# A change to a kernel

A Trainium2 kernel in raw Bass. Each change is traced through the code before it is run; then its result is given, and at the end why.

## The inputs

From the reference program:

~~~python
D_MODEL = 1024
BATCH = 1
SEQ = 512
DEPTH = 1
DEC_BATCH = 1
DEC_SEQ = 32
PAST_LEN = 512
CHUNK = 64
HEAD_DIM = 64
N_HEADS = D_MODEL // HEAD_DIM
N_KV_HEADS = 4
GROUP = N_HEADS // N_KV_HEADS
WINDOW = 128
N_BUCKETS = 32
MAX_DISTANCE = 128
CONV_WIDTH = 3
D_CONV = D_MODEL
N_GROUPS = 8
EXPERTS_PER_GROUP = 8
N_EXPERTS = N_GROUPS * EXPERTS_PER_GROUP
TOP_K_IN_GROUP = 2
D_EXPERT = 512
EXPERT_BLOCK = 128
RMS_EPS = 1e-6
Q_COLS = N_HEADS * HEAD_DIM
KV_COLS = N_KV_HEADS * HEAD_DIM
COL_SIZES = (Q_COLS, KV_COLS, KV_COLS, D_CONV, D_CONV, D_CONV, D_MODEL, D_MODEL)
SPLIT_POINTS = tuple(int(v) for v in np.cumsum(COL_SIZES)[:-1])
IN_COLS = sum(COL_SIZES)
kernel_name = "hybrid_swa_shortconv_hiermoe_stream_step"
_drawn_inputs = setup_inputs
def setup_inputs(seed: int = 0) -> dict:
    key = jax.random.key(seed)
    ks = jax.random.split(key, 26)
    f32 = jnp.float32
    L = DEPTH
    rows = min(WINDOW, PAST_LEN)
    def nrm(k, shape, scale):
        return jax.random.normal(k, shape, f32) * scale
    return {
        "x_prompt": nrm(ks[0], (BATCH, SEQ, D_MODEL), 1.0),
        "x_sample": nrm(ks[1], (DEC_BATCH, DEC_SEQ, D_MODEL), 1.0),
        "state_attn_k": nrm(ks[2], (L, DEC_BATCH, rows, N_KV_HEADS, HEAD_DIM), 1.0),
        "state_attn_v": nrm(ks[3], (L, DEC_BATCH, rows, N_KV_HEADS, HEAD_DIM), 1.0),
        "state_conv": nrm(ks[4], (L, DEC_BATCH, CONV_WIDTH - 1, D_CONV), 1.0),
        "c_prompt": nrm(ks[5], (BATCH, D_MODEL), 1.0),
        "c_sample": nrm(ks[6], (DEC_BATCH, D_MODEL), 1.0),
        "rel_bias": nrm(ks[7], (N_BUCKETS, N_HEADS), 0.5),
        "w_ada": nrm(ks[8], (L, D_MODEL, 6 * D_MODEL), D_MODEL ** -0.5),
        "b_ada": nrm(ks[9], (L, 6 * D_MODEL), 0.02),
        "norm1_w": 1.0 + nrm(ks[10], (L, D_MODEL), 0.05),
        "w_in": nrm(ks[11], (L, D_MODEL, IN_COLS), D_MODEL ** -0.5),
        "q_norm_w": 1.0 + nrm(ks[12], (L, HEAD_DIM), 0.05),
        "k_norm_w": 1.0 + nrm(ks[13], (L, HEAD_DIM), 0.05),
        "attn_sinks": nrm(ks[14], (L, N_HEADS), 1.0),
        "conv_w": nrm(ks[15], (L, CONV_WIDTH, D_CONV), CONV_WIDTH ** -0.5),
        "w_out": nrm(ks[16], (L, D_MODEL, D_MODEL), D_MODEL ** -0.5),
        "norm2_w": 1.0 + nrm(ks[17], (L, D_MODEL), 0.05),
        "w_router_group": nrm(ks[18], (L, D_MODEL, N_GROUPS), D_MODEL ** -0.5),
        "b_router_group": nrm(ks[19], (L, N_GROUPS), 0.01),
        "w_router_expert": nrm(ks[20], (L, N_GROUPS, D_MODEL, EXPERTS_PER_GROUP), D_MODEL ** -0.5),
        "b_router_expert": nrm(ks[21], (L, N_GROUPS, EXPERTS_PER_GROUP), 0.01),
        "w_gate": nrm(ks[22], (L, N_EXPERTS, D_MODEL, D_EXPERT), D_MODEL ** -0.5),
        "w_up": nrm(ks[23], (L, N_EXPERTS, D_MODEL, D_EXPERT), D_MODEL ** -0.5),
        "w_down": nrm(ks[24], (L, N_EXPERTS, D_EXPERT, D_MODEL), D_EXPERT ** -0.5),
    }
def setup_inputs(seed=0):
    import zlib
    import numpy as np
    out = dict(_drawn_inputs(seed))
    spreads = {}
    factors = {'q_norm_w': 8.0, 'attn_sinks': 15.204, 'b_router_group': 8.0, 'b_router_expert': 5.416}
    for name, (base, spread) in spreads.items():
        noise = np.random.default_rng([zlib.crc32(name.encode()), seed]).standard_normal(out[name].shape)
        drawn = base * np.exp(spread * noise) if base else spread * noise
        out[name] = jnp.asarray(drawn.astype(out[name].dtype))
    for name, factor in factors.items():
        out[name] = (out[name] * factor).astype(out[name].dtype)
    return out
~~~

## The kernel

This version passes the check below. Parts that the changes do not touch are left out, as marked.

~~~python
from contextlib import ExitStack
import concourse.bass as bass
from concourse import mybir
F32 = mybir.dt.float32
F32R = mybir.dt.float32r
BF16 = mybir.dt.bfloat16
F16 = mybir.dt.float16
U32 = mybir.dt.uint32
I32 = mybir.dt.int32
ALU = mybir.AluOpType
ACT = mybir.ActivationFunctionType
AX = mybir.AxisListType
P = 128
D = 1024
# ... lines 15 to 18 left out
HD = 64
# ... lines 20 to 23 left out
NE = NG * EPG
# ... lines 25 to 33 left out
C_Q, C_K, C_V, C_B = 0, NH * HD, (NH + NKV) * HD, (NH + 2 * NKV) * HD
# ... lines 35 to 39 left out
FIRST = 1
NSING = NE // 2
NDOUB = 17
NBLK = NSING + NDOUB
NBODY = NSING // 2
OOB = 2048.0
HOLE = 41
NLEAD = 4
ORDER = (0, 1, 4, 2, 3)
O_EXP, O_SING, O_DOUB = 0, NE + NDOUB, NE + NDOUB + NSING + 1
O_SUM = O_DOUB + NDOUB + 1
O_N = O_SUM + 2
# ... lines 52 to 54 left out
        self.eng, self.sem, self.base, self.n = eng, sem, 0, 0
# ... lines 56 to 65 left out
def encoder_step(nc, ins, outs):
    g = ins
    y_p, y_s, nk_p, nv_p, ncv_p, nk_s, nv_s, ncv_s = outs
    with ExitStack() as ctx:
# ... lines 70 to 80 left out
        def sem(name):
            return ctx.enter_context(nc.semaphore(name))
# ... lines 83 to 90 left out
        wkv_hi, w_hi4, h_hi, w_lo4, w_lo2, w_hi2 = rounded("ws", [KV_HI, W_HI, H_HI, W_LO, W_LO2, W_HI2])
        ws = sb("ws", [P, 6, 4096])
        wflat = ws[:, :, :].rearrange("p s n -> p (s n)")
# ... lines 94 to 106 left out
        kvcur = sb("kvcur", [P, SEQ + WIN + DEC + 6 * HD])
# ... lines 108 to 110 left out
        oinfo = sb("oinfo", [1, O_N], I32)
# ... lines 112 to 167 left out
        mtmp = region(o + 11 * D, D)
# ... lines 169 to 182 left out
        iota64 = early(NE)
# ... lines 184 to 196 left out
        shift_e = region(o + 12 * D + 960, NE)
# ... lines 198 to 202 left out
        step = short(NE)
# ... lines 204 to 207 left out
        cmpe = hid_at[:, 0:NE]
        full = hid_at[:, NE:NE + NSING]
        down_home = Home(region(o + 15 * D, DE))
        sd = down_home(2 * NE)
        ends = down_home(2 * NE)
        iota128 = down_home(P)
        bedges = down_home(NBLK)
        stab, icol, expc, nsing = (down_home(1) for _ in range(4))
        oddi, odd = down_home(1).bitcast(U32), down_home(1)
# ... lines 217 to 223 stand in the diff
        dest = last_home(2 * NTT)
        desti = last_home(2 * NTT).bitcast(U32)
        dblk = last_home(2 * NTT).bitcast(U32)
        drow = last_home(2 * NTT).bitcast(U32)
        val = last_home(2 * NTT)
        obuf = last_home(O_N)
        row_home = Home(region(o + 9 * D, D))
        rowhot = row_home(NTT * P).bitcast(F16).rearrange("p (i n) -> p i n", i=2 * NTT)
# ... lines 232 to 252 left out
        ps = ctx.enter_context(nc.psum_tensor("ps", [P, 8, 512], F32))
        w_in = g["w_in"][0].rearrange("(k p) c -> p k c", p=P)
        w_ada = g["w_ada"][0].rearrange("(k p) c -> p k c", p=P)
        w_out = g["w_out"][0].rearrange("(k p) c -> p k c", p=P)
# ... lines 257 to 259 left out
        mats = (wge, wue, wde)
        wi = [ws[:, 4 + i // 4, (i % 4) * 1024:(i % 4) * 1024 + 1024].rearrange("p (k n) -> p k n", k=KT8)
              for i in range(6)]
        def tiles(ap, n):
            return [ap[:, 1024 * i:1024 * i + 1024].rearrange("p (k n) -> p k n", k=KT8) for i in range(n)]
        wi_hi = tiles(w_hi4, 4) + tiles(w_hi2, 2)
        wi_lo = tiles(w_lo4, 4) + tiles(w_lo2, 2)
        wk_lo = w_hi2.rearrange("p (k n) -> p k n", k=KT8)
        wk = ws[:, 5, 2048:4096].rearrange("p (k n) -> p k n", k=KT8)
# ... lines 269 to 275 stand in the diff
            return ps[:, 2 * buf:2 * buf + 2, 0:HALF]
        def halves(ap):
            return ap.rearrange("p (h n) -> p h n", h=2)
        rows_ld, state_ld, misc_ld = sem("rows_ld"), sem("state_ld"), sem("misc_ld")
        tile_ld = [sem(f"tile_ld{t}") for t in range(NTT)]
# ... lines 281 to 287 stand in the diff
        biasrow_st, ada_st = sem("biasrow_st"), sem("ada_st")
        h2_st = [sem(f"h2_st{i}") for i in range(2)]
        out_st, kout_st = sem("out_st"), sem("kout_st")
        kdup_st = sem("kdup_st")
        const_rdy, zero_rdy = sem("const_rdy"), sem("zero_rdy")
        setup_mm, fm_rdy, cpad_rdy, brow_rdy, pastT_rdy = (sem(n) for n in ("setup_mm", "fm_rdy", "cpad_rdy", "brow_rdy", "pastT_rdy"))
        ada_mm = sem("ada_mm")
        modrow_rdy, modT_mm, ab_rdy = sem("modrow_rdy"), sem("modT_mm"), sem("ab_rdy")
# ... lines 296 to 303 left out
        oT_used, ada_evac, qn_rdy, s_mm, ttr_done = (sem(n) for n in ("oT_used", "ada_evac", "qn_rdy", "s_mm", "ttr_done"))
        exp_rdy, pn_rdy, pT_mm, pT_rdy, pv_mm = (sem(n) for n in ("exp_rdy", "pn_rdy", "pT_mm", "pT_rdy", "pv_mm"))
        kcur_rdy = sem("kcur_rdy")
        merged_rdy = sem("merged_rdy")
        mix_mm, mix_used, x1_rdy, sq2_rdy, xq_rdy, x1s_ld, x1_ld = (sem(n) for n in ("mix_mm", "mix_used", "x1_rdy", "sq2_rdy", "xq_rdy", "x1s_ld", "x1_ld"))
        h2_rdy, h2T_mm, h2T_rdy, rt_mm = (sem(n) for n in ("h2_rdy", "h2T_mm", "h2T_rdy", "rt_mm"))
        top_rdy, exps_rdy, wts_rdy = (sem(n) for n in ("top_rdy", "exps_rdy", "wts_rdy"))
        route_cst, M_rdy, cum_mm, dest_rdy = (sem(n) for n in ("route_cst", "M_rdy", "cum_mm", "dest_rdy"))
# ... lines 312 to 318 stand in the diff
                                                   "y_mid", "y_dve", "y_free", "y_st"))
        fin_rdy = sem("fin_rdy")
        act_ch, dve_ch, pool_ch, pool_ch2 = (sem(n) for n in ("act_ch", "dve_ch", "pool_ch", "pool_ch2"))
        block = ctx.enter_context(nc.Block())
        def hold(eng):
            held_at[0] += 1
            at = held_at[0] - 1
            cell = held[:, at:at + 1] if at < 64 else misc[:, 1122 + at:1123 + at]
# ... lines 327 to 345 left out
        def low_part(eng, t, k):
            c = token_cols(t)
            return eng.tensor_tensor(hT_lo[:, k, c], hT[:, k, c], hT_hi[:, k, c].bitcast(F32), ALU.subtract)
# ... lines 349 to 351 left out
        def _(sp):
# ... lines 353 to 362 left out
            sp.dma_start(wo_at[0].rearrange("p (k n) -> p k n", n=D), w_out[:, 0:3, :]).then_inc(wo_ld, 16)
# ... lines 364 to 366 left out
            for a in range(2):
                sp.wait_ge(kn_rdy, a + 1)
                for h in range(2):
                    sp.dma_start(kTd[HD * (1 - h):HD * (1 - h) + HD, 2 * a + h, :],
                                 kTd[HD * h:HD * h + HD, 2 * a + h, :]).then_inc(kdup_st, 16)
            sp.wait_ge(v_rdy, NTT)
            sp.dma_start(nv_p[0, 0].rearrange("s h d -> s (h d)"), vT[:, 3, :]).then_inc(out_st, 16)
            sp.dma_start(nv_s[0, 0, WIN - DEC:WIN].rearrange("s h d -> s (h d)"), vT[0:DEC, 5, :]).then_inc(out_st, 16)
            with sp.Fori(0, NJ - 1) as j:
                for i in range(6):
                    sp.wait_ge(proj_mm, 2 + 6 * j + i + 1)
                    sp.dma_start(wi[i], w_in[:, :, bass.ds(WI_COL[i] + P + P * j, P)]).then_inc(wi_ld[i], 16)
                    if i == 1:
                        sp.wait_ge(ada_mm, j + 5)
# ... lines 381 to 394 stand in the diff
            for q in range(4):
                sp.dma_start(xq[32 * q:32 * q + 32, :], g["x_sample"][0, :, 256 * q:256 * q + 256]).then_inc(mods_ld, 16)
                sp.dma_start(g1q[32 * q:32 * q + 32, :], bass.AP(mod_dram, 8 * D + 256 * q, [[0, 32], [1, 256]])).then_inc(mods_ld, 16)
            for dst, part in ((a2bc, 4), (b2bc, 3)):
                sp.dma_start(dst[0:DEC, 1, :], bass.AP(mod_dram, (6 + part) * D, [[0, DEC], [1, D]])).then_inc(mods_ld, 16)
            for s in range(2):
                sp.dma_start(g2bc[:, s, :], bass.AP(mod_dram, (6 * s + 5) * D, [[0, P], [1, D]])).then_inc(mods_ld, 16)
            for s in (2, 5):
                sp.dma_start(ws[:, s, :], mats[s // 2][FIRST + s % 2]).then_inc(slot_ld[s], 16)
            sp.wait_ge(xq_rdy, 1)
# ... lines 405 to 418 stand in the diff
                return sp.value_load(oinfo[0:1, bass.ds(at, 1)], min_val=0, max_val=most)
            def load_single(blk):
                of = [expert(2 * blk + e) for e in range(2)]
                chunks = flag(blk + O_SING, 2)
                def half_loads(halves):
                    for s in range(6):
                        if s % 2 in halves:
                            sp.wait_ge(slot_used[s], blk)
                            sp.dma_start(ws[:, s, :], mats[s // 2][bass.ds(of[s % 2], 1)].rearrange("e p n -> p (e n)")).then_inc(slot_ld[s], 16)
                        else:
                            sp.sem_inc(slot_ld[s], 16)
# ... lines 430 to 434 left out
            def load_double(k):
                of = expert(k + NE)
                for s in range(3):
                    sp.wait_ge(doub_used[s], k + 1)
                    sp.dma_start(wdoub[s], mats[s][bass.ds(of, 1)].rearrange("e p n -> p (e n)")).then_inc(doub_ld[s], 16)
# ... lines 440 to 442 left out
            with sp.Fori(1, NBODY - NLEAD) as k:
                load_single(2 * k + (2 * NLEAD + 1))
                doubles = flag(k + O_DOUB)
                with sp.If(doubles > 0):
                    load_double(k)
                load_single(2 * k + (2 * NLEAD + 2))
            with sp.Fori(NBODY - NLEAD, NDOUB) as k:
# ... lines 450 to 455 stand in the diff
            for t, (_, rows, _) in enumerate(TILES):
                sp.dma_start(ws[0:rows, t, 0:2 * D],
                             yc_dram[2 * P * t:2 * P * t + 2 * rows, :].rearrange("(p c) n -> p (c n)", c=2)).then_inc(tile_ld[t], 16)
            for t, (_, rows, _) in enumerate(TILES):
                sp.wait_ge(fin_rdy, t + 1)
                sp.dma_start(y_rows[t], ws[0:rows, t, 0:D]).then_inc(out_st, 16)
            sp.wait_ge(out_st, 16 * (6 + NTT))
            sp.wait_ge(kout_st, 32)
        @block.gpsimd
        def _(pool):
# ... lines 466 to 474 left out
            for h in range(2):
                pool.wait_ge(const_rdy, 5 + h)
                pool.memset(bones[HD * h:HD * h + HD, HD * h:HD * h + HD], 1.0).then_inc(const_rdy, 1)
# ... lines 478 to 508 left out
            def halve(i, j, count):
# ... lines 510 to 513 left out
                pool.tensor_tensor(wi_lo[i], wi[i], wi_hi[i].bitcast(F32), ALU.subtract).then_inc(w_low, 1)
# ... lines 515 to 518 left out
            pool.tensor_tensor(wv_lo, wv, wv_hi.bitcast(F32), ALU.subtract).then_inc(wv_low, 1)
# ... lines 520 to 534 left out
            pool.tensor_copy(vcur[:, :, :], vT[:, :, 0:HD]).then_inc(kcur_rdy, 1)
# ... lines 536 to 541 left out
            with pool.Fori(0, NJ - 1) as j:
# ... lines 543 to 554 left out
                pool.tensor_copy(vcur[:, :, :], vT[:, :, bass.ds(HD * kv, HD)]).then_inc(kcur_rdy, 1)
# ... lines 556 to 562 left out
            pool.iota(iota64, [[1, NE]], base=0, channel_multiplier=0, allow_small_or_imprecise_dtypes=True).then_inc(route_cst, 1)
            pool.memset(wts[:, :, :, :], 0.0).then_inc(route_cst, 1)
            pool.iota(iota128, [[1, P]], base=0, channel_multiplier=0, allow_small_or_imprecise_dtypes=True).then_inc(route_cst, 1)
            pool.iota(icol, [[0, 1]], base=0, channel_multiplier=1, allow_small_or_imprecise_dtypes=True).then_inc(route_cst, 1)
# ... lines 567 to 602 left out
                pool.wait_ge(y_st[c], 16 * k + 16)
                hold(nc.gpsimd).then_inc(y_free[c], 1)
            for i in range(2):
                pool.wait_ge(h2_st[i], 16 * ((NTT + 1 - i) // 2))
            pool.wait_ge(route_cst, 10)
            pool.wait_ge(table_rdy, 1)
            hold(nc.gpsimd)
            pool.indirect_dma_start(
# ... lines 611 to 616 stand in the diff
            gather(slice(1, 2), 0)
# ... lines 618 to 624 stand in the diff
                    with pool.If(chunks > 0):
                        gather_and_scatter(2 * i + (2 * at + u), 0, 0)
            with pool.Fori(0, NLEAD) as i:
                chs[0].enter(i, 4)
                singles_at(i, 0)
            chs[0].leave(NLEAD)
            def doubles_at(k):
                doubles = pool.value_load(oinfo[0:1, bass.ds(k + O_DOUB, 1)], min_val=0, max_val=1)
                with pool.If(doubles > 0):
                    gather_and_scatter(k, 1, NSING)
# ... lines 635 to 640 left out
            with pool.Fori(NBODY - NLEAD, NDOUB) as k:
# ... lines 642 to 644 left out
        def _(pe):
# ... lines 646 to 731 left out
            def k_rows_out():
                pe.wait_ge(kn_rdy, 2)
                pe.wait_ge(ss_used, 3)
                for i, (c0, rows) in enumerate(((SEQ - WIN, WIN), (SEQ + WIN, DEC))):
                    for q in range(NKV):
                        r = slice(HD * (q % 2), HD * (q % 2) + HD)
                        at = 2 * HD * i + HD * (q // 2)
                        last = nc.tensor.transpose(ps[0:rows, S_BANK[0][q % 2], at:at + HD], kTd[r, q, c0:c0 + rows], ident[r, r])
# ... lines 740 to 752 left out
            def turn(j):
                def step(i, buf, free, count, hooks=()):
# ... lines 755 to 761 left out
                def scores(t):
# ... lines 763 to 774 left out
                    for hh in range(2):
                        nc.tensor.matmul(ps[:, S_BANK[t % 2][hh], 0:n], qT[HD * hh:HD * hh + HD, c0:c0 + P],
                                         kcur[HD * hh:HD * hh + HD, k0:k0 + n], start=True, stop=True).then_inc(s_mm, 1)
# ... lines 778 to 789 left out
                def p_times_v(t):
# ... lines 791 to 794 left out
                    for kk in range(first, 2):
                        m = min(P, n - P * kk + w0)
                        tile = (t - 1 + kk) if t < 4 else 4 + kk
                        for hh in range(2):
                            r = slice(HD * hh, HD * hh + HD)
# ... lines 800 to 803 left out
                step(0, 0, a_free, 1 + 3 * j)
                step(1, 1, b_free, 1 + 3 * j, [(1, q_sumsq)])
                ada(None, 0, 5, 0, 16 * j + 32)
                if isinstance(j, int):
                    k_rows_out()
                step(2, 0, a_free, 2 + 3 * j, [(k, scores, t) for t, k in enumerate(S_AT)])
                step(3, 1, b_free, 2 + 3 * j)
                step(4, 0, a_free, 3 + 3 * j, [(k, p_transposes if what == "T" else p_times_v, t) for k, what, t in PV_AT])
                step(5, 1, b_free, 3 + 3 * j)
# ... lines 813 to 819 stand in the diff
                c0, rows, _ = TILES[t]
                pe.wait_ge((a_free, b_free)[n % 2], 1 + 3 * NJ)
                if n >= 2:
                    pe.wait_ge(mix_used, n - 1)
# ... lines 824 to 830 stand in the diff
                                                    wo[k][:, 256 * q:256 * q + 256], start=(k == 0), stop=(k == KT8 - 1))
                    else:
                        for h in range(2):
                            last = nc.tensor.matmul(ps[0:rows, 2 * (n % 2) + h, 0:512], merged[:, k, c0:c0 + rows],
                                                    wo[k][:, 512 * h:512 * h + 512],
                                                    start=(k == 0), stop=(k == KT8 - 1))
                    for at, what in hooks:
                        if at == k:
# ... lines 839 to 895 left out
            def slots_of_tokens():
# ... lines 897 to 903 left out
            def experts_of_items():
                pe.wait_ge(items_rdy, 1)
                nc.tensor.matmul(ps[0:1, 5, 0:P], expc, ident[:, :], start=True, stop=True).then_inc(items_mm, 1)
# ... lines 907 to 943 left out
            def single(blk, between=()):
                pe.wait_ge(mxT_act[0], blk + 1)
                pe.wait_ge(mxT_dve[0], blk + 1)
                for m in range(2):
                    w = [ws[:, 2 * m + e, :].rearrange("p (k n) -> p k n", k=KT8) for e in range(2)]
                    gate_up(0, m, w, [(slot_ld[2 * m + e], 16 * blk + 16) for e in range(2)], slot_used[2 * m:2 * m + 2],
                            between if m == 0 else ())
                rows_transposed(blk + 1, 0)
                hidden_transposed(blk, 0)
                w = [ws[:, 4 + e, :].rearrange("p (k n) -> p k n", k=4) for e in range(2)]
                down(w, [(slot_ld[4 + e], 16 * blk + 16) for e in range(2)], slot_used[4:6])
                pe.wait_ge(mxT_act[0], blk + 2)
                pe.wait_ge(mxT_dve[0], blk + 2)
            def double(k):
                rows_transposed(k, 1)
                pe.wait_ge(mxT_act[1], k + 1)
                pe.wait_ge(mxT_dve[1], k + 1)
                for m in range(2):
                    w = wdoub[m].rearrange("p (k n) -> p k n", k=KT8)
                    gate_up(1, m, [w, w], [(doub_ld[m], 16 * k + 16)], [doub_used[m]])
                hidden_transposed(k, 1)
                w = wdoub[2].rearrange("p (k n) -> p k n", k=4)
# ... lines 966 to 973 stand in the diff
            def singles_at(i, at):
                for u in range(2):
                    chunks = pe.value_load(oinfo[0:1, bass.ds(2 * i + (O_SING + 2 * at + u), 1)], min_val=0, max_val=2)
                    with pe.If(chunks > 0):
                        single(2 * i + (2 * at + u))
            with pe.Fori(1, NLEAD) as i:
                singles_at(i, 0)
            def doubles_at(k):
                doubles = pe.value_load(oinfo[0:1, bass.ds(k + O_DOUB, 1)], min_val=0, max_val=1)
                with pe.If(doubles > 0):
# ... lines 984 to 987 left out
            with pe.Fori(NBODY - NLEAD, NDOUB) as k:
                doubles_at(k)
        @block.scalar
        def _(act):
# ... lines 992 to 998 left out
            for r0, name in ((R_QN, "q_norm_w"), (R_KN, "k_norm_w")):
                for h in range(2):
                    act.dma_start(pack[r0:r0 + 1, HD * h:HD * h + HD], g[name]).then_inc(rows_ld, 16)
# ... lines 1002 to 1016 left out
            nc.scalar.activation(biasrow[0:NH, :], ps[0:NH, 4, 0:NREL], ACT.Copy, scale=float(HD) ** 0.5).then_inc(brow_rdy, 1)
# ... lines 1018 to 1033 left out
            def root(count):
                act.wait_ge(ss_mm, count)
                nc.scalar.activation(halves(rq), ps[:, 6:8, 0:HALF], ACT.Sqrt, bias=epsc, scale=1.0 / HD).then_inc(ss_used, 1)
# ... lines 1037 to 1134 left out
                act.wait_ge(*gate_done)
                nc.scalar.activation(sg, ps[:, 0, :], ACT.Silu).then_inc(silu_rdy[c], 1)
                if c == 0:
                    rows_out(k + 1, 0)
            rows_out(0, 0)
            nc.scalar.activation(xT[0][:, 4:8, :], ps[:, 3, :].rearrange("p (k n) -> p k n", k=4), ACT.Copy).then_inc(mxT_dve[0], 1)
            act.wait_ge(wts_rdy, 1)
            act.dma_start(w_dram[0:8 * P, :].rearrange("(t p c) s -> p t (c s)", t=4, c=2),
# ... lines 1143 to 1149 stand in the diff
                    with act.If(chunks > 0):
                        hidden(2 * i + (2 * at + u), 0, (slot_used[1], 2 * i + (2 * at + u + 1)))
            with act.Fori(0, NLEAD) as i:
                singles_at(i, 0)
            def doubles_at(k):
                doubles = act.value_load(oinfo[0:1, bass.ds(k + O_DOUB, 1)], min_val=0, max_val=1)
                with act.If(doubles > 0):
                    rows_out(k, 1)
# ... lines 1158 to 1161 left out
            with act.Fori(NBODY - NLEAD, NDOUB) as k:
                doubles_at(k)
        @block.vector
        def _(dve):
# ... lines 1166 to 1171 left out
            for t, (_, rows, _) in enumerate(TILES):
                V.tensor_scalar(xt[t][0:rows, :], xt[t][0:rows, :], rstd[0:rows, t:t + 1], None, ALU.mult).then_inc(xn_rdy, 1)
            dve.wait_ge(setup_mm, 3)
            for a in range(2):
                for h in range(2):
                    last = V.tensor_copy(kTd[HD * h:HD * h + HD, 2 * a + h, SEQ:SEQ + WIN],
                                         ps[HD * h:HD * h + HD, 6, P + P * a:2 * P + P * a])
# ... lines 1179 to 1184 left out
            for c in range(2):
                V.tensor_copy(abT[:, 1, 4 * c:4 * c + 4, :], modT[:, 0, c, :, 0:2])
                for s in range(2):
                    last = V.scalar_tensor_tensor(out=abT[:, 0, 4 * c:4 * c + 4, s], in0=modT[:, 1, c, :, s], scalar=1.0,
                                                  in1=fm[:, R_N1 + 4 * c:R_N1 + 4 * c + 4], op0=ALU.add, op1=ALU.mult)
            last.then_inc(ab_rdy, 1)
            dve.wait_ge(ab_rdy, 1)
            def modulated(t):
                c0, rows, s = TILES[t]
                dve.wait_ge(xT_mm, t + 1)
                for k in range(0, 4):
                    V.tensor_scalar(hT[:, k, c0:c0 + rows], ps[:, 2 * (t % 3) + k // 4, P * (k % 4):P * (k % 4) + rows],
                                    abT[:, 0, k, s:s + 1], abT[:, 1, k, s:s + 1], ALU.mult, ALU.add).then_inc(hT_dve, 1)
# ... lines 1198 to 1204 left out
            V.tensor_tensor(wk_lo, wk, wk_hi.bitcast(F32), ALU.subtract).then_inc(kv_low, 1)
# ... lines 1206 to 1210 left out
            for a in range(2):
# ... lines 1212 to 1216 left out
                for h in range(2):
                    for c0, k0, n in ((PAD, 0, SEQ), (SAMP, SEQ + WIN, DEC)):
                        r = slice(HD * h, HD * h + HD)
                        last = V.scalar_tensor_tensor(out=kTd[r, 2 * a + h, k0:k0 + n], in0=kraw[a][r, c0:c0 + n],
                                                      scalar=fm[r, R_KN:R_KN + 1], in1=rq[r, c0:c0 + n],
                                                      op0=ALU.mult, op1=ALU.mult)
# ... lines 1223 to 1230 left out
            def turn(j):
# ... lines 1232 to 1234 left out
                V.tensor_scalar(nskp, sink[:, bass.ds(2 * j, 2)], -1.0, None, ALU.mult)
# ... lines 1236 to 1238 left out
                V.scalar_tensor_tensor(out=qT[:, 0:NT], in0=qraw, scalar=fm[:, R_QN:R_QN + 1], in1=rq,
                                       op0=ALU.mult, op1=ALU.mult).then_inc(qn_rdy, 1)
                dve.wait_ge(ada_mm, j + 5)
                V.tensor_tensor(adaout, ps[:, 5, 0:P], bada[:, j + 4, :], ALU.add).then_inc(ada_evac, 1)
                if isinstance(j, int):
                    for i, rows in enumerate((WIN, DEC)):
                        dve.wait_ge(outT_mm, 4)
                        V.tensor_copy(kout[0:rows, i, :].rearrange("p (b a d) -> p a b d", b=2, a=2),
                                      ps[0:rows, 4:8:2, 2 * HD * i:2 * HD * i + 2 * HD].rearrange("p a (b d) -> p a b d", b=2)).then_inc(outT_rdy, 1)
                dve.wait_ge(bias_ld, 16 * j + 16)
                V.memset(bt[0:HD, :, 3 * HD:4 * HD], MASKED)
                ch(V.memset(bt[HD:P, :, 0:HD], MASKED))
                for i, (t, hh) in enumerate(ITEMS):
# ... lines 1252 to 1255 left out
                    V.tensor_tensor_reduce(out=s_all[0:rows, i, w0:w0 + n], in0=ps[0:rows, S_BANK[t % 2][hh], 0:n],
                                           in1=bt[0:rows, hh, w0:w0 + n], scale=-float(HD) ** -0.5, scalar=nskp[0:rows, hh:hh + 1],
# ... lines 1258 to 1260 left out
                V.tensor_tensor(halves(cu), both(0), halves(cbuf), ALU.mult).then_inc(a_free, 1)
# ... lines 1262 to 1264 left out
                for i, (t, hh) in enumerate(ITEMS):
                    rows = TILES[t][1]
                    _, w0, n = window(t)
                    last = V.tensor_scalar(s_all[0:rows, i, w0:w0 + n], s_all[0:rows, i, w0:w0 + n], den[0:rows, i:i + 1],
                                           None, ALU.mult)
# ... lines 1270 to 1276 left out
                ch(V.tensor_scalar(cv[:, 2:NT], cu[:, 0:NT - 2], cw[0], None, ALU.mult))
                for r in (1, 2):
                    ch(V.scalar_tensor_tensor(out=cv[:, 2:NT], in0=cu[:, r:NT - 2 + r], scalar=cw[r], in1=cv[:, 2:NT],
                                              op0=ALU.mult, op1=ALU.add))
                dve.wait_ge(b_free, 3 + 3 * j)
                ch(V.tensor_tensor(cv, cv, sgc, ALU.mult))
                dve.wait_ge(pv_mm, 5 * j + 5)
                dve.wait_ge(a_free, 4 + 3 * j)
                V.tensor_tensor(tmpA[:, PAD:PAD + SEQ], ps[:, O_BANK, :], sga[:, PAD:PAD + SEQ], ALU.mult)
                V.tensor_tensor(tmpA[:, SAMP:NT], ps[:, OS_BANK, 0:DEC], sga[:, SAMP:NT], ALU.mult).then_inc(oT_used, 1)
# ... lines 1287 to 1290 left out
                V.tensor_tensor(halves(tB), both(1), halves(cv), ALU.mult).then_inc(b_free, 1)
# ... lines 1292 to 1301 left out
            ch(V.scalar_tensor_tensor(out=a2bc[:, 0, :], in0=a2bc[:, 0, :], scalar=1.0, in1=n2bc, op0=ALU.add, op1=ALU.mult))
            dve.wait_ge(x1_ld, 16 * 4)
            dve.wait_ge(router_ld, 16 * 11)
            def residual(n):
                t = ORDER[n]
                dve.wait_ge(mix_mm, n + 1)
                if t == 4:
                    dve.wait_ge(mods_ld, 16 * 12)
                    V.tensor_tensor(g1q, ps[:, 2 * (n % 2), 0:256], g1q, ALU.mult).then_inc(mix_used, 1)
# ... lines 1311 to 1316 left out
                V.tensor_tensor(mtmp.rearrange("p (h n) -> p h n", h=2), ps[:, b:b + 2, :],
                                g1bc[:, 0, :].rearrange("p (h n) -> p h n", h=2), ALU.mult).then_inc(mix_used, 1)
                dve.wait_ge(mix_used, n + 1)
                V.tensor_tensor(x1[:, t, :], x1[:, t, :], mtmp, ALU.add).then_inc(x1_rdy, 1)
            def modulate(n):
# ... lines 1322 to 1325 left out
                ch(V.scalar_tensor_tensor(out=h2b[0:rows, n % 2, :], in0=x1[0:rows, t, :], scalar=rstd2[0:rows, t:t + 1],
                                          in1=a2bc[0:rows, s, :], op0=ALU.mult, op1=ALU.mult))
                V.tensor_tensor(h2b[0:rows, n % 2, :], h2b[0:rows, n % 2, :], b2bc[0:rows, s, :], ALU.add).then_inc(h2_rdy, 1)
            def top_two(n):
# ... lines 1330 to 1337 left out
                ch(V.tensor_scalar(gone[r, :], iota64[r, 0:NG], gidx[r, t:t + 1], None, ALU.is_equal))
                ch(V.tensor_tensor(prod1[r], logit[r, t, NG:72].rearrange("p (g e) -> p g e", g=NG),
                                   gone[r, :].rearrange("p (g o) -> p g o", o=1).to_broadcast([rows, NG, EPG]), ALU.mult))
                ch(V.tensor_reduce(e8[r, :], prod1[r].rearrange("p g e -> p e g"), AX.X, ALU.add))
# ... lines 1342 to 1344 left out
                ch(V.scalar_tensor_tensor(out=eid[r, t, :], in0=gidx[r, t:t + 1].to_broadcast([rows, 2]), scalar=float(EPG),
                                          in1=eid[r, t, :], op0=ALU.mult, op1=ALU.add))
                V.tensor_tensor(M2[r, 2 * t:2 * t + 2, :], iota64[r, :].rearrange("p (o n) -> p o n", o=1).to_broadcast([rows, 2, NE]),
                                eid[r, t, :].rearrange("p (i o) -> p i o", o=1).to_broadcast([rows, 2, NE]), ALU.is_equal).then_inc(M_rdy, 1)
# ... lines 1349 to 1359 left out
            ch(V.scalar_tensor_tensor(out=a2bc[0:DEC, 1, :], in0=a2bc[0:DEC, 1, :], scalar=1.0, in1=n2bc[0:DEC, :],
                                      op0=ALU.add, op1=ALU.mult))
# ... lines 1362 to 1367 left out
            V.tensor_tensor(gsh, logit[:, :, 0:NG], gm8[:, :, 0:1].to_broadcast([P, NTT, NG]), ALU.subtract).then_inc(top_rdy, 1)
            V.tensor_tensor(dlt, em8[:, :, 1], em8[:, :, 0], ALU.subtract).then_inc(top_rdy, 1)
            M4 = M2.rearrange("p (t c) n -> p t c n", c=2)
            dve.wait_ge(route_cst, 11)
            def column(v, n):
                return v.rearrange("p (i o) -> p i o", o=1).to_broadcast([P, 2 * NTT, n])
            def row(v, n):
                return v.rearrange("p (o n) -> p o n", o=1).to_broadcast([P, 2 * NTT, n])
# ... lines 1376 to 1378 left out
            first = slice(FIRST, FIRST + 2)
            ch(V.tensor_tensor(qz, cum[:, :, first], qoff.rearrange("p (o e) -> p o e", o=1).to_broadcast([P, NTT, 2]), ALU.add))
            ch(V.scalar_tensor_tensor(out=qz, in0=cum[:, :, first], scalar=float(CAP), in1=qz, op0=ALU.is_lt, op1=ALU.mult))
            ch(V.tensor_tensor(qzz.rearrange("p (t c) e -> p t c e", c=2), M4[:, :, :, first],
                               qz.rearrange("p t (o e) -> p t o e", o=1).to_broadcast([P, NTT, 2, 2]), ALU.mult))
            ch(V.tensor_reduce(qrow, qzz, AX.X, ALU.add))
            ch(V.tensor_scalar(qrow, qrow, -1.0, None, ALU.add))
            V.tensor_tensor(rowhot, column(qrow, P), row(iota128, P), ALU.is_equal).then_inc(dest_rdy, 1)
            ch(V.tensor_scalar(ci, ps[:, 7, NE * NTT:NE * NTT + NE], float(CAP - 1), None, ALU.add))
# ... lines 1388 to 1390 left out
            V.tensor_scalar(cur[:, 0:1], ps[:, 4, 0:1], 1024.0, None, ALU.add).then_inc(table_rdy, 1)
            ch(V.tensor_copy(sd, sdi))
            ch(V.tensor_scalar(sd[:, NE:NE + 1], sd[:, NE:NE + 1], sd[:, 0:1], 1.0, ALU.add, ALU.max))
            V.memset(sd[:, 0:FIRST], 0.0)
            ch(V.memset(sd[:, first], 1.0))
            ch(V.tensor_tensor_scan(ends, onesrow, sd, 0.0, ALU.mult, ALU.add))
            ch(V.tensor_tensor(starts, ends, sd, ALU.subtract))
            V.tensor_copy(oddi, ends[:, NE - 1:NE])
# ... lines 1399 to 1407 stand in the diff
            ch(V.tensor_tensor(step, step, sd[:, 0:NE], ALU.mult))
            def over_tiles(v):
                return v.rearrange("p (o n) -> p o n", o=1).to_broadcast([P, NTT, NE])
            ch(V.scalar_tensor_tensor(out=far, in0=cum, scalar=float(CAP), in1=over_tiles(step), op0=ALU.is_lt, op1=ALU.mult))
            ch(V.tensor_tensor(rank, cum, over_tiles(tab), ALU.add))
            ch(V.tensor_tensor(rank, rank, far, ALU.add))
# ... lines 1414 to 1419 stand in the diff
            V.tensor_tensor(rowhot, column(drow, P), row(iota128, P), ALU.is_equal)
# ... lines 1421 to 1452 stand in the diff
            dve.wait_ge(exps_rdy, 2)
            ch(V.tensor_scalar(dsum, dex, 1.0, None, ALU.add))
            ch(V.reciprocal(dsum, dsum))
            ch(V.tensor_tensor(gw, dsum, gw, ALU.mult))
            for s, t in ((0, slice(0, 4)), (1, slice(4, 5))):
                V.tensor_copy(wts[:, t, 0, s], gw[:, t])
                last = V.tensor_tensor(wts[:, t, 1, s], gw[:, t], dex[:, t], ALU.mult)
# ... lines 1460 to 1463 left out
            def hidden(k, c, up_done, down_done):
                dve.wait_ge(silu_rdy[c], k + 1)
                dve.wait_ge(*up_done)
                V.tensor_tensor(hh_, sg, ps[:, 1, :], ALU.mult).then_inc(hm_rdy[c], 1)
# ... lines 1468 to 1474 left out
                V.tensor_scalar(yb[c], g2bc[:, 0, :], wsl[:, 2 * c:2 * c + 1], None, ALU.mult).then_inc(y_mid[c], 1)
                dve.wait_ge(y_mid[c], 2 * k + 1)
                V.scalar_tensor_tensor(out=yb[c], in0=g2bc[:, 1, :], scalar=wsl[:, 2 * c + 1:2 * c + 2], in1=yb[c],
                                       op0=ALU.mult, op1=ALU.add).then_inc(y_mid[c], 1)
                dve.wait_ge(y_mid[c], 2 * k + 2)
                dve.wait_ge(*down_done)
                V.tensor_tensor(yb[c].rearrange("p (h n) -> p h n", h=2), ps[:, 4:6, :], yb[c].rearrange("p (h n) -> p h n", h=2),
                                ALU.mult).then_inc(y_dve[c], 1)
            for c in range(2):
# ... lines 1484 to 1490 stand in the diff
                    with dve.If(chunks > 0):
                        k = 2 * i + (2 * at + u)
                        done = 2 * i + (2 * at + u + 1)
                        hidden(k, 0, (slot_used[3], done), (slot_used[5], done))
            with dve.Fori(0, NLEAD) as i:
                singles_at(i, 0)
            def doubles_at(k):
                doubles = dve.value_load(oinfo[0:1, bass.ds(k + O_DOUB, 1)], min_val=0, max_val=1)
                with dve.If(doubles > 0):
# ... lines 1500 to 1504 left out
            with dve.Fori(NBODY - NLEAD, NDOUB) as k:
                doubles_at(k)
            for t, (_, rows, _) in enumerate(TILES):
                y0, y1 = ws[0:rows, t, 0:D], ws[0:rows, t, D:2 * D]
# ... lines 1509 to 1520 left out
_INS = ["x_prompt", "x_sample", "state_attn_k", "state_attn_v", "state_conv", "c_prompt", "c_sample", "rel_bias",
        "w_ada", "b_ada", "norm1_w", "w_in", "q_norm_w", "k_norm_w", "attn_sinks", "conv_w", "w_out", "norm2_w",
        "w_router_group", "b_router_group", "w_router_expert", "b_router_expert", "w_gate", "w_up", "w_down"]
_OUTS = [(1, SEQ, D), (1, DEC, D), (1, 1, WIN, NKV, HD), (1, 1, WIN, NKV, HD), (1, 1, 2, D),
         (1, 1, WIN, NKV, HD), (1, 1, WIN, NKV, HD), (1, 1, 2, D)]
# ... lines 1526 to 1541 left out
~~~

## The check

Each version is built for the chip and then run in the instruction-level simulator with its race detector on. The run must end, and the outputs must be finite and agree with the reference within bounds. A version can fail by a data race, a semaphore race, a deadlock, NaN or inf, wrong values, a read of memory that it has not written, or a refusal by the build. The simulator fills memory that was never written with NaN and refuses most reads of bytes that still belong to an earlier tile.

## Change 1, to the kernel above

~~~diff
--- before.py
+++ after.py
@@ -217,7 +217,7 @@
         gsum, gw, dlt, dex, dsum = (down_home(NTT) for _ in range(5))
         tokc = down_home(3).bitcast(F16)[:, 0:NTT]
         qoff = down_home(2)
-        ends_s = sd[:, 0:NE]
+        ends_s = mtmp[:, 0:NE]
         last_home = Home(mflat[:, 4096:NJ * NT])
         gsh = last_home(8 * NTT).rearrange("p (t n) -> p t n", t=NTT)
         gexp = last_home(8 * NTT).rearrange("p (t n) -> p t n", t=NTT)
@@ -269,7 +269,7 @@
         hT_hi = h_hi.rearrange("p (k n) -> p k n", k=KT8)
         wstage = [ws[:, 0, :].rearrange("p (k n) -> p k n", k=KT8)]
         wrows = [ws[:, i, :].rearrange("p (k n) -> p k n", k=2) for i in range(4)]
-        wo_at = [wflat[:, 13312:16384], wflat[:, 16384:20480], wflat[:, 12288:13312]]
+        wo_at = [wflat[:, 13312:16384], wflat[:, 16384:20480], wflat[:, 4096:5120]]
         wo = [wo_at[0][:, D * k:D * k + D] for k in range(3)] + [wo_at[1][:, D * k:D * k + D] for k in range(4)] + [wo_at[2]]
         WI_COL = [C_Q, C_C, C_U, C_GC, C_GA, C_B]
         def both(buf):
@@ -281,7 +281,7 @@
         ada_ld = [sem(f"ada_ld{i}") for i in range(4)]
         wk_ld, wv_ld = sem("wk_ld"), sem("wv_ld")
         wi_ld = [sem(f"wi_ld{i}") for i in range(6)]
-        wo_ld, wo7_ld = sem("wo_ld"), sem("wo7_ld")
+        wo_ld = sem("wo_ld")
         bias_ld, g1_ld, mods_ld = sem("bias_ld"), sem("g1_ld"), sem("mods_ld")
         slot_ld = [sem(f"slot_ld{i}") for i in range(6)]
         router_ld = sem("router_ld")
@@ -312,7 +312,7 @@
         slot_mm, table_rdy, oinfo_rdy = sem("slot_mm"), sem("table_rdy"), sem("oinfo_rdy")
         slot_used = [sem(f"slot_used{i}") for i in range(6)]
         doub_ld, doub_used = ([sem(f"doub_{n}{i}") for i in range(3)] for n in ("ld", "used"))
-        items_mm, items_rdy = sem("items_mm"), sem("items_rdy")
+        items_mm, items_rdy, ends_rdy, flag_rdy = (sem(n) for n in ("items_mm", "items_rdy", "ends_rdy", "flag_rdy"))
         xg_ld = [sem(f"xg_ld{i}") for i in range(2)]
         mxT_mm, mxT_act, mxT_dve, silu_rdy, hm_rdy, hTm_mm, hTm_rdy, y_mid, y_dve, y_free, y_st = (
             [sem(f"{n}{c}") for c in "sd"] for n in ("mxT_mm", "mxT_act", "mxT_dve", "silu_rdy", "hm_rdy", "hTm_mm", "hTm_rdy",
@@ -381,14 +381,13 @@
                         sp.dma_start(wstage[0], w_ada[:, :, bass.ds(5 * 512 + 512 * j, 512)]).then_inc(ada_ld[0], 16)
             sp.wait_ge(proj_mm, 2 + 6 * (NJ - 1) + 4)
             sp.dma_start(wo_at[1].rearrange("p (k n) -> p k n", n=D), w_out[:, 3:7, :]).then_inc(wo_ld, 16)
-            sp.dma_start(ws[:, 1, :], mats[0][FIRST + 1]).then_inc(slot_ld[1], 16)
+            sp.dma_start(wo_at[2], w_out[:, 7, :]).then_inc(wo_ld, 16)
             sp.wait_ge(kcur_rdy, 2 * NJ)
             sp.wait_ge(ada_st, 32 * NJ)
             sp.dma_start(g1bc[:, 0, :], bass.AP(mod_dram, 2 * D, [[0, P], [1, D]])).then_inc(g1_ld, 16)
             sp.wait_ge(ada_mm, 12)
             sp.dma_start(ws[:, 0, :], mats[0][FIRST]).then_inc(slot_ld[0], 16)
             sp.wait_ge(proj_mm, 2 + 6 * NJ)
-            sp.dma_start(wo_at[2], w_out[:, 7, :]).then_inc(wo7_ld, 16)
             sp.wait_ge(merged_rdy, NJ)
             sp.wait_ge(ada_st, 32 * NJ)
             sp.wait_ge(g1_ld, 16 * 4)
@@ -405,14 +404,14 @@
             for q in range(4):
                 sp.dma_start(x1[0:DEC, 4, 256 * q:256 * q + 256], xq[32 * q:32 * q + 32, :]).then_inc(x1s_ld, 16)
             sp.wait_ge(mix_mm, NTT)
-            for s in (3, 4):
+            for s in (1, 3, 4):
                 sp.dma_start(ws[:, s, :], mats[s // 2][FIRST + s % 2]).then_inc(slot_ld[s], 16)
             sp.dma_start(wdoub[0], mats[0][0]).then_inc(doub_ld[0], 16)
             sp.wait_ge(rt_mm, NTT)
             sp.wait_ge(xg_ld[0], 16)
             for m in (1, 2):
                 sp.dma_start(wdoub[m], mats[m][0]).then_inc(doub_ld[m], 16)
-            sp.wait_ge(oinfo_rdy, 1)
+            sp.wait_ge(oinfo_rdy, 2)
             def expert(item):
                 return sp.value_load(oinfo[0:1, bass.ds(item + O_EXP, 1)], min_val=0, max_val=NE - 1)
             def flag(at, most=1):
@@ -450,6 +449,7 @@
                 doubles = flag(k + O_DOUB)
                 with sp.If(doubles > 0):
                     load_double(k)
+            sp.wait_ge(oinfo_rdy, 3)
             stored = [sp.value_load(oinfo[0:1, O_SUM + c:O_SUM + c + 1], min_val=1, max_val=NSING + 1) for c in range(2)]
             for c in range(2):
                 sp.wait_ge(y_free[c], stored[c])
@@ -611,6 +611,21 @@
                 out=xg[0], out_offset=None, in_=h2_dram,
                 in_offset=bass.IndirectOffsetOnAxis(ap=cur[:, 0:1], axis=0),
                 bounds_check=NTOK - 1, oob_is_err=False).then_inc(xg_ld[0], 16)
+            pool.wait_ge(ends_rdy, 1)
+            total = ends_s[0:1, NE - 1:NE]
+            singles, doubles = obuf[0:1, O_SING:O_SING + NSING], obuf[0:1, O_DOUB:O_DOUB + NDOUB]
+            pool.memset(obuf[0:1, O_SING:O_SUM], 0.0).then_inc(flag_rdy, 1)
+            pool.tensor_scalar(full[0:1, :], iota64[0:1, 1:NE:2], total, None, ALU.is_lt).then_inc(flag_rdy, 1)
+            pool.tensor_tensor(stab[0:1, 0:1], ends[0:1, 2 * NE - 1:2 * NE], ends[0:1, NE - 1:NE], ALU.subtract).then_inc(flag_rdy, 1)
+            pool.wait_ge(flag_rdy, 3)
+            pool.tensor_scalar(singles, iota64[0:1, 0:NE:2], total, None, ALU.is_lt).then_inc(flag_rdy, 1)
+            half = full[0:1, HOLE // 2:HOLE // 2 + 1]
+            pool.tensor_tensor(half, half, shift_e[0:1, NE - 1:NE], ALU.subtract).then_inc(flag_rdy, 1)
+            pool.tensor_scalar(doubles, iota64[0:1, 0:NDOUB], stab[0:1, 0:1], None, ALU.is_lt).then_inc(flag_rdy, 1)
+            pool.wait_ge(flag_rdy, 6)
+            pool.tensor_tensor(singles, singles, full[0:1, :], ALU.add).then_inc(flag_rdy, 1)
+            pool.wait_ge(flag_rdy, 7)
+            pool.tensor_copy(oinfo[0:1, O_SING:O_SUM], obuf[0:1, O_SING:O_SUM]).then_inc(oinfo_rdy, 1)
             pool.wait_ge(mxT_mm[0], 1)
             pool.wait_ge(xg_ld[0], 16)
             pool.wait_ge(table_rdy, 3)
@@ -618,7 +633,7 @@
             ch(pool.memset(xg[1], 0.0))
             gather(slice(NSING, NSING + 1), 1)
             pool.wait_ge(w_st, 32)
-            pool.wait_ge(oinfo_rdy, 1)
+            pool.wait_ge(oinfo_rdy, 2)
             def singles_at(i, at):
                 for u in range(2):
                     chunks = pool.value_load(oinfo[0:1, bass.ds(2 * i + (O_SING + 2 * at + u), 1)], min_val=0, max_val=2)
@@ -813,7 +828,7 @@
             turn(0)
             with pe.Fori(1, NJ) as j:
                 turn(j)
-            pe.wait_ge(wo_ld, 32)
+            pe.wait_ge(wo_ld, 48)
             pe.wait_ge(merged_rdy, NJ - 1)
             def mix(n, hooks=()):
                 t = ORDER[n]
@@ -824,7 +839,6 @@
                 for k in range(KT8):
                     if n == 0 and k == KT8 - 1:
                         pe.wait_ge(merged_rdy, NJ)
-                        pe.wait_ge(wo7_ld, 16)
                     if t == 4:
                         for q in range(4):
                             last = nc.tensor.matmul(ps[32 * q:32 * q + 32, 2 * (n % 2), 0:256], merged[:, k, c0:c0 + rows],
@@ -966,8 +980,9 @@
                 down([w, w], [(doub_ld[2], 16 * k + 16)], [doub_used[2]])
             keep_clock(18)
             rows_transposed(0, 0)
-            single(0, [(3, slots_of_tokens), (5, experts_of_items)])
-            pe.wait_ge(oinfo_rdy, 1)
+            experts_of_items()
+            single(0, [(3, slots_of_tokens)])
+            pe.wait_ge(oinfo_rdy, 2)
             second = pe.value_load(oinfo[0:1, O_SING + 1:O_SING + 2], min_val=0, max_val=2)
             with pe.If(second > 0):
                 single(1)
@@ -1143,7 +1158,7 @@
                           wts[:, 0:4].rearrange("p t c s -> p t (c s)")).then_inc(w_st, 16)
             act.dma_start(w_dram[8 * P:2 * NTOK, :].rearrange("(p c) s -> p (c s)", c=2),
                           wts[0:DEC, 4].rearrange("p c s -> p (c s)")).then_inc(w_st, 16)
-            act.wait_ge(oinfo_rdy, 1)
+            act.wait_ge(oinfo_rdy, 2)
             def singles_at(i, at):
                 for u in range(2):
                     chunks = act.value_load(oinfo[0:1, bass.ds(2 * i + (O_SING + 2 * at + u), 1)], min_val=0, max_val=2)
@@ -1399,9 +1414,16 @@
             ch(V.tensor_scalar(nsing, ends[:, NE - 1:NE], -float(NSING), None, ALU.add))
             ch(V.tensor_scalar(oddi, oddi, 1, None, ALU.bitwise_and))
             ch(V.tensor_copy(odd, oddi))
-            V.tensor_scalar(shift_e, ends[:, 0:NE], float(HOLE + 1), odd, ALU.is_ge, ALU.mult)
+            ch(V.tensor_scalar(shift_e, ends[:, 0:NE], float(HOLE + 1), odd, ALU.is_ge, ALU.mult))
+            V.tensor_tensor(ends_s, ends[:, 0:NE], shift_e, ALU.add).then_inc(ends_rdy, 1)
+            V.scalar_tensor_tensor(out=cmpe[NE:P, :], in0=ends[NE:P, NE:], scalar=float(NE), in1=ends[NE:P, NE - 1:NE].to_broadcast([HD, NE]),
+                                   op0=ALU.add, op1=ALU.subtract)
             ch(V.tensor_scalar(shift_s, starts[:, 0:NE], float(HOLE), odd, ALU.is_ge, ALU.mult))
+            dve.wait_ge(ends_rdy, 1)
+            V.tensor_scalar(cmpe[0:NE, :], ends_s[0:NE, :], icol[0:NE, :], None, ALU.is_le)
+            V.tensor_scalar(cmpe[NE:P, :], cmpe[NE:P, :], icol[NE:P, :], None, ALU.is_le)
             ch(V.tensor_tensor(starts[:, 0:NE], starts[:, 0:NE], shift_s, ALU.add))
+            V.tensor_reduce(expc, cmpe, AX.X, ALU.add).then_inc(items_rdy, 1)
             ch(V.tensor_scalar(tab, starts[:, NE:], nsing, float(P), ALU.subtract, ALU.mult))
             ch(V.scalar_tensor_tensor(out=tab, in0=sd[:, 0:NE], scalar=-float(CAP), in1=tab, op0=ALU.mult, op1=ALU.add))
             ch(V.scalar_tensor_tensor(out=step, in0=starts[:, 0:NE], scalar=float(CAP), in1=tab, op0=ALU.mult, op1=ALU.subtract))
@@ -1414,6 +1436,8 @@
             ch(V.tensor_tensor(prod.rearrange("p (t c) n -> p t c n", c=2), M4,
                                rank.rearrange("p t (o n) -> p t o n", o=1).to_broadcast([P, NTT, 2, NE]), ALU.mult))
             ch(V.tensor_reduce(dest, prod, AX.X, ALU.add))
+            dve.wait_ge(items_mm, 1)
+            V.tensor_scalar(oinfo[0:1, O_EXP:O_EXP + NE + NDOUB], ps[0:1, 5, 0:NE + NDOUB], float(NE - 1), None, ALU.min).then_inc(oinfo_rdy, 1)
             ch(V.tensor_copy(desti, dest))
             V.tensor_scalar(dblk, desti, 7, None, ALU.logical_shift_right)
             ch(V.tensor_scalar(drow, desti, P - 1, None, ALU.bitwise_and))
@@ -1421,32 +1445,15 @@
             ch(V.tensor_tensor(blkhot, column(dblk, NBLK), row(bedges, NBLK), ALU.is_equal))
             V.tensor_tensor(blkhot, blkhot, column(val, NBLK), ALU.mult).then_inc(dest_rdy, 1)
             ch(V.memset(dsti[:, NBLK:NBLK + 2], int(OOB)))
-            ch(V.tensor_tensor(ends_s, ends[:, 0:NE], shift_e, ALU.add))
-            V.tensor_scalar(cmpe[0:NE, :], ends_s[0:NE, :], icol[0:NE, :], None, ALU.is_le)
-            ch(V.scalar_tensor_tensor(out=cmpe[NE:P, :], in0=ends[NE:P, NE:], scalar=float(NE), in1=ends[NE:P, NE - 1:NE].to_broadcast([HD, NE]),
-                                      op0=ALU.add, op1=ALU.subtract))
-            ch(V.tensor_scalar(cmpe[NE:P, :], cmpe[NE:P, :], icol[NE:P, :], None, ALU.is_le))
-            V.tensor_reduce(expc, cmpe, AX.X, ALU.add).then_inc(items_rdy, 1)
             dve.wait_ge(slot_mm, 2)
             V.tensor_scalar(dsti[:, 0:NBLK], ps[:, 6, 0:NBLK], OOB, None, ALU.add).then_inc(table_rdy, 1)
             dve.wait_ge(table_rdy, 2)
             V.tensor_scalar(toki[:, :], dsti[:, :], 1, None, ALU.logical_shift_right).then_inc(table_rdy, 1)
-            dve.wait_ge(items_mm, 1)
-            V.tensor_scalar(obuf[0:1, O_EXP:O_EXP + NE + NDOUB], ps[0:1, 5, 0:NE + NDOUB], float(NE - 1), None, ALU.min)
-            total = ends_s[0:1, NE - 1:NE]
-            V.tensor_scalar(obuf[0:1, O_SING:O_SING + NSING], iota64[0:1, 0:NE:2], total, None, ALU.is_lt)
-            V.memset(obuf[0:1, O_SING + NSING:O_SING + NSING + 1], 0.0)
-            ch(V.tensor_scalar(full[0:1, :], iota64[0:1, 1:NE:2], total, None, ALU.is_lt))
-            half = full[0:1, HOLE // 2:HOLE // 2 + 1]
-            V.tensor_tensor(half, half, shift_e[0:1, NE - 1:NE], ALU.subtract)
-            V.memset(obuf[0:1, O_DOUB + NDOUB:O_DOUB + NDOUB + 1], 0.0)
-            ch(V.tensor_scalar(stab[0:1, 0:1], ends[0:1, 2 * NE - 1:2 * NE], ends[0:1, NE - 1:NE], None, ALU.subtract))
-            ch(V.tensor_scalar(obuf[0:1, O_DOUB:O_DOUB + NDOUB], iota64[0:1, 0:NDOUB], stab[0:1, 0:1], None, ALU.is_lt))
-            ch(V.tensor_reduce(obuf[0:1, O_SUM:O_SUM + 1], obuf[0:1, O_SING:O_SING + NSING], AX.X, ALU.add))
-            V.tensor_scalar(obuf[0:1, O_SUM:O_SUM + 1], obuf[0:1, O_SUM:O_SUM + 1], 1.0, None, ALU.add)
-            ch(V.tensor_tensor(obuf[0:1, O_SING:O_SING + NSING], obuf[0:1, O_SING:O_SING + NSING], full[0:1, :], ALU.add))
-            ch(V.tensor_scalar(obuf[0:1, O_SUM + 1:O_SUM + 2], stab[0:1, 0:1], 1.0, None, ALU.add))
-            V.tensor_copy(oinfo[:, :], obuf[0:1, :]).then_inc(oinfo_rdy, 1)
+            used = step[0:1, 0:NSING]
+            ch(V.tensor_scalar(used, iota64[0:1, 0:NE:2], ends_s[0:1, NE - 1:NE], None, ALU.is_lt))
+            ch(V.tensor_reduce(obuf[0:1, O_SUM:O_SUM + 1], used, AX.X, ALU.add))
+            ch(V.tensor_tensor(obuf[0:1, O_SUM + 1:O_SUM + 2], ends[0:1, 2 * NE - 1:2 * NE], ends[0:1, NE - 1:NE], ALU.subtract))
+            V.tensor_scalar(oinfo[0:1, O_SUM:O_SUM + 2], obuf[0:1, O_SUM:O_SUM + 2], 1.0, None, ALU.add).then_inc(oinfo_rdy, 1)
             dve.wait_ge(exps_rdy, 1)
             ch(V.tensor_reduce(gsum, gexp, AX.X, ALU.add))
             ch(V.reciprocal(gw, gsum))
@@ -1484,7 +1491,7 @@
                 hold(nc.vector).then_inc(y_free[c], 1)
             for m in range(3):
                 hold(nc.vector).then_inc(doub_used[m], 1)
-            dve.wait_ge(oinfo_rdy, 1)
+            dve.wait_ge(oinfo_rdy, 2)
             def singles_at(i, at):
                 for u in range(2):
                     chunks = dve.value_load(oinfo[0:1, bass.ds(2 * i + (O_SING + 2 * at + u), 1)], min_val=0, max_val=2)
~~~

### Trace

1. The diff in order:
- `ends_s` moves from `sd` to `mtmp[:, 0:NE]`.
- `wo_at[2]` moves from wflat 12288:13312 (slot 3) to 4096:5120 (slot 1).
- `wo7_ld` goes, and `ends_rdy` and `flag_rdy` appear.
- SP: the row 7 load goes early on `wo_ld`, the slot 1 load goes after `mix_mm`, the wait on `oinfo_rdy` becomes 2, and a wait of 3 precedes the `O_SUM` loads.
- Pool: a block on `flag_rdy` computes flags into `obuf`, `full`, `stab` and `oinfo[O_SING:O_SUM]`. Its later wait becomes 2.
- PE: `wo_ld` 48, no `wo7_ld`, `experts_of_items` before `single(0)`, wait 2.
- ACT: wait 2.
- DVE: `ends_s`, `cmpe` and `expc` move earlier. `oinfo` is written in two pieces, each raising `oinfo_rdy`. Wait 2.

2. Does `wo_at[2]` in slot 1 meet another writer? Columns 4096:5120 are the first quarter of `ws[:, 1, :]`. The old code loaded all of `ws[:, 1, :]` at the same place, after `proj_mm` 2+6*(NJ-1)+4, so the slot is already free there. The new slot 1 load waits for `mix_mm` NTT, after every read of `wo[7]`. Closed by `sp.wait_ge(mix_mm, NTT)`.

3. Does `wo_ld` reach 48? The loads are `wo_at[0]`, `wo_at[1]` and `wo_at[2]`, 16 each. The total is 48, and a wait for the full total proves all three. PE waits 48 before `mix`, which covers the dropped `wo7_ld` wait. Slot 1's single load of 16 still precedes `single(0)`, whose wait is 16*0+16. Closed.

4. Are the reordered DVE steps sound? `shift_e` is now under `ch`, then `ends_s` is written and raises `ends_rdy`. The compares follow `dve.wait_ge(ends_rdy, 1)`. The first write of `cmpe[NE:P, :]` is followed by a `ch` on a later DVE instruction before it is read. `expc` is reduced after another `ch`. `ends_s` leaves `sd` alone, which `step * sd` reads later, so moving the addition forward does not spoil `sd`. Other tenants of the `mtmp` region lie in lines left out; its printed user, `residual`, is earlier DVE work.

5. Does the earlier `experts_of_items` deadlock? PE: `rows_transposed(0, 0)` needs the first gather, which Pool issues after `table_rdy` 1. DVE raises that before the `sd` work. PE then waits `items_rdy`, raised by DVE without any new PE dependency, and gives `items_mm`. DVE waits `items_mm`, writes the expert numbers from bank 5, and goes on to `dest_rdy` and `slot_mm`. `slots_of_tokens` sits inside `single(0)`, after that. No cycle in the printed lines. Bank 5 is written next by `down`, after a hidden stage that DVE enters only later.

6. Are the Pool operands right? All are SBUF, so the rule in the Trainium skill's PSUM page that GpSimd cannot touch PSUM holds. That engine's page warns that consecutive Pool instructions are no barrier between cores. Here every dependent step waits: `flag_rdy` 3 after the memset, `full` and `stab`; 6 after `singles`, `half` and `doubles`; 7 after the sum. The memset spans O_SING:O_SUM, 33 + 18 = 51 cells, and zeroes both trailing cells. Values match the removed DVE formulas. `obuf[O_SUM:]` is DVE's alone, disjoint from Pool's cells. Closed.

7. What does `oinfo_rdy` count? Three increments:
- E: DVE, `oinfo[0:1, O_EXP:...]`, after `items_mm`.
- F: Pool, `pool.tensor_copy(oinfo[0:1, O_SING:O_SUM], ...).then_inc(oinfo_rdy, 1)`.
- S: DVE, `oinfo[0:1, O_SUM:O_SUM + 2]`, after `slot_mm` 2 and `table_rdy` 2.
Waits for 2 are meant as E and F. E precedes S in DVE's program. Is F ordered before S?

8. S's predecessors: DVE's chain of `ends_rdy` (its own), `items_mm`, `slot_mm` 2 and `table_rdy` 2 (its own). `slot_mm` comes from PE in `single(0)`, which needs `mxT_act[0]` and `mxT_dve[0]`, hence the first gather. Pool's flag block stands after the gather in its queue, and nothing it raises there (`flag_rdy`, F) is waited on by PE or DVE before S. The gather's semaphore `xg_ld[0]` counts the DMA, not the flag block. Pool's later work, after the block, feeds nothing S depends on in the printed lines. So F and S are unordered.

9. With values: E gives 1. If F is next, 2 means E+F. If S comes first, 2 means E+S, and SP, ACT and DVE proceed. They then read `oinfo[O_SING + ...]` by `value_load`, which F has not yet written. Both orders are allowed.

10. The DVE case is plainer. DVE issues E and S itself and then `dve.wait_ge(oinfo_rdy, 2)`. Its own two increments meet that wait with F never having happened. It then loads `O_SING + 2*at + u`, Pool's bytes. Pool's own wait is safe, since F precedes it in the same queue, and there 2 means E+F or later.

11. Could the timing save it? In a typical run Pool's seven small instructions finish while PE transposes and multiplies, so F likely lands before S and the values come out right. That is timing, not order. A detector that asks which increments can meet a wait sees {E, F} and {E, S}. The wait of 3 for `O_SUM` is the full total and is sound.

12. Weighing. The weight move, the `ends_s` move, the Pool arithmetic and the PE order close. The fault is one counter fed by DVE twice and Pool once, with a threshold below the total and no order between Pool's increment and DVE's second. A data race on the flag cells of `oinfo` is its consequence. The forecast is a refusal for a semaphore race on `oinfo_rdy` at the waits for 2.

Verdict before the run: it fails with a semaphore race (chance of passing: 8 in 100).

### Result

The version failed with a semaphore race.

~~~text
SemaphoreRace: DVE (I-5084) increments semaphore 209:oinfo_rdy from 2 to 3 and is not ordered after SP (I-194)'s wait for it >= 2, which can be met by Pool (I-964) (incremented it to 1) and also by this update: on hardware the wait may pass after either.
~~~

## Trying a fix

Steps 7 to 10 found this: DVE (I-5084) is S, Pool (I-964) is F, and SP (I-194) is the wait for 2 on 209:oinfo_rdy. S can leave that counter. `ends_rdy` suits: every use is printed, only DVE raises it, and no semaphore is added.

~~~diff
--- before.py
+++ after.py
@@ -450,5 +450,5 @@
                 with sp.If(doubles > 0):
                     load_double(k)
-            sp.wait_ge(oinfo_rdy, 3)
+            sp.wait_ge(ends_rdy, 2)
             stored = [sp.value_load(oinfo[0:1, O_SUM + c:O_SUM + c + 1], min_val=1, max_val=NSING + 1) for c in range(2)]
             for c in range(2):
@@ -1454,5 +1454,5 @@
             ch(V.tensor_reduce(obuf[0:1, O_SUM:O_SUM + 1], used, AX.X, ALU.add))
             ch(V.tensor_tensor(obuf[0:1, O_SUM + 1:O_SUM + 2], ends[0:1, 2 * NE - 1:2 * NE], ends[0:1, NE - 1:NE], ALU.subtract))
-            V.tensor_scalar(oinfo[0:1, O_SUM:O_SUM + 2], obuf[0:1, O_SUM:O_SUM + 2], 1.0, None, ALU.add).then_inc(oinfo_rdy, 1)
+            V.tensor_scalar(oinfo[0:1, O_SUM:O_SUM + 2], obuf[0:1, O_SUM:O_SUM + 2], 1.0, None, ALU.add).then_inc(ends_rdy, 1)
             dve.wait_ge(exps_rdy, 1)
             ch(V.tensor_reduce(gsum, gexp, AX.X, ALU.add))
~~~

`oinfo_rdy` now totals 2, so each wait for 2 needs both E and F. On `ends_rdy` DVE waits for 1 before it raises 2, so S follows the increment that Pool's wait for 1 counts. SP's wait for 2 is the full total and covers both `O_SUM` cells. The remaining risk is a hidden overlap of `mtmp`, `step` or `stab` with tenants in lines left out. A pass is likely. Chance of passing: 85 in 100.

The patched version passed the check.

The run confirms the cause: with the `O_SUM` increment on `ends_rdy`, the check reports nothing more, and the overlaps feared in lines left out did not show; the patched version was not run on a chip. The patch cures the fault. Both hunks belong to one move, so neither is proven alone. It gives up no overlap and no part of the change.

## Why change 1 failed

The message applies this rule: an increment that a wait for a lower count did not mean, and that can meet it too, must be ordered after that wait, or after the increments it counted. Before the change `oinfo_rdy` had one increment and every wait asked for that one.

On a chip the waits could pass before Pool's flags are written. The engines synchronize only through semaphores, as the Trainium skill's architecture overview says. Whether the timing ever occurs is not run.

The trace in hindsight. The forecast was right. Steps 7 to 9 decided it. Step 10's case, DVE meeting its own wait, follows from the code; the message names SP's wait. Step 9's "E gives 1" is not forced: in the run Pool's increment made it 1, though the ambiguity of the 2 is the same. Step 10 calls Pool's own wait safe because Pool's copy stands earlier in the same queue, but queue order alone gives issue and not completion; the `ch(pool.memset(xg[1], 0.0))` in between likely closes that. Step 11 counts seven Pool instructions, but the block has eight: seven that raise `flag_rdy` and the copy. Recounts agree: `wo_ld` 3 × 16 = 48; flag cells (32 + 1) + (17 + 1) = 51; `flag_rdy` 3, 6, 7. The patched version settles the doubts of steps 2 to 6 in the simulator only, since it keeps the weight move, the `ends_s` move and the Pool block. Step 4 on `mtmp` and step 5 on deadlock rested partly on left-out lines. Step 11 on typical timing was a guess, though the message's order, with Pool's increment before DVE's last, fits it.

To carry over. When one ready semaphore is split among writers on several engines and some waits stop below the total, list every set of increments that can reach each threshold; any increment not meant that can stand in for a meant one must be ordered after that wait, or after the increments that the wait counts, or moved to another semaphore where its order is sound, or the wait must be raised to the full total.
